# A change to a kernel

A Trainium2 kernel in Tile. Each change is traced through the code before it is run; then its result is given, and at the end why.

## The inputs

From the reference program:

~~~python
D_MODEL = 1024
BATCH = 1
SEQ = 512
DEPTH = 2
CHUNK = 64
N_A = DEPTH // 2
N_B = DEPTH - N_A
HGRN_EXPAND = 128
HGRN_HEADS = D_MODEL // 128
HGRN_FDIM = HGRN_HEADS * HGRN_EXPAND
HGRN_VDIM = D_MODEL // HGRN_HEADS
DIFF_HEADS = D_MODEL // 128
DIFF_HEAD_DIM = D_MODEL // DIFF_HEADS // 2
Q_BLOCK = 128
REL_BUCKETS = 32
REL_MAX_DIST = 128
D_FF = 4 * D_MODEL
EPS = 1e-6
NEG_INF = -1e30
kernel_name = "yoco_hgrn2_diffattn_trunk"
_drawn_inputs = setup_inputs
def setup_inputs(seed: int = 0) -> dict:
    key = jax.random.key(seed)
    ks = jax.random.split(key, 24)
    D = D_MODEL
    def w(k, shape, fan_in):
        return jax.random.normal(k, shape, jnp.float32) * fan_in ** -0.5
    def gain(k, shape):
        return 1.0 + 0.05 * jax.random.normal(k, shape, jnp.float32)
    return {
        "x": jax.random.normal(ks[0], (BATCH, SEQ, D), jnp.float32),
        "a_norm_pre": gain(ks[1], (N_A, D)),
        "a_norm_post": gain(ks[2], (N_A, D)),
        "a_w_in": w(ks[3], (N_A, D, 2 * HGRN_FDIM + 2 * D), D),
        "a_lb": 0.1 * jax.random.normal(ks[4], (N_A, HGRN_FDIM), jnp.float32),
        "a_gate_norm": gain(ks[5], (N_A, HGRN_VDIM)),
        "a_w_out": w(ks[6], (N_A, D, D), D),
        "kv_norm": gain(ks[7], (D,)),
        "w_kv": w(ks[8], (D, 2 * D), D),
        "b_norm_pre": gain(ks[9], (N_B, D)),
        "b_norm_post": gain(ks[10], (N_B, D)),
        "b_w_q": w(ks[11], (N_B, D, D), D),
        "b_lambda": 0.1 * jax.random.normal(ks[12], (N_B, 4, DIFF_HEAD_DIM), jnp.float32),
        "b_subln": gain(ks[13], (N_B, 2 * DIFF_HEAD_DIM)),
        "b_w_out": w(ks[14], (N_B, D, D), D),
        "rel_bias": 0.2 * jax.random.normal(ks[15], (REL_BUCKETS, 2 * DIFF_HEADS), jnp.float32),
        "mlp_norm_pre": gain(ks[16], (DEPTH, D)),
        "mlp_norm_post": gain(ks[17], (DEPTH, D)),
        "mlp_w_up": w(ks[18], (DEPTH, D, D_FF), D),
        "mlp_w_down": w(ks[19], (DEPTH, D_FF, D), D_FF),
    }
def setup_inputs(seed=0):
    import zlib
    import numpy as np
    out = dict(_drawn_inputs(seed))
    spreads = {}
    factors = {'b_norm_pre': 4.135}
    for name, (base, spread) in spreads.items():
        noise = np.random.default_rng([zlib.crc32(name.encode()), seed]).standard_normal(out[name].shape)
        drawn = base * np.exp(spread * noise) if base else spread * noise
        out[name] = __import__('jax').numpy.asarray(drawn.astype(out[name].dtype))
    for name, factor in factors.items():
        out[name] = (out[name] * factor).astype(out[name].dtype)
    return out
~~~

## The kernel

This version passes the check below. Parts that the changes do not touch are left out, as marked.

~~~python
import math
from contextlib import ExitStack
from itertools import chain
import concourse.bass as bass
import concourse.tile as tile
from concourse import mybir
from concourse._compat import with_exitstack
F32 = mybir.dt.float32
F32R = mybir.dt.float32r
I32 = mybir.dt.int32
U8 = mybir.dt.uint8
AF = mybir.ActivationFunctionType
ALU = mybir.AluOpType
AX = mybir.AxisListType
P = 128
D = 1024
S = 512
NH = 8
EPS = 1e-6
LAM_INIT = 0.8 - 0.6 * math.exp(-0.3 * 1)
LEVELS = (1, 2, 4, 8, 16, 32)
NB = 640
NREP = 32
CHAIN_AHEAD = 300
W_XSUM, W_XRSTD = 10.0, 6.3
W_POST, W_POST_LAST = 4.0, 3.4
W_NEW, W_NEWSUM, W_RSTD = 5.8, 9.7, 4.5
W_GATE_FIRST, W_GATE, W_LEVEL = 10.0, 5.7, 2.15
W_KEYS, W_STATE = 1.5, 0.8
W_HEAD, W_STORE = 11.7, 5.5
W_QK, W_NEXT, W_P, W_PER_TILE, W_PT = 3.6, 0.94, 5.0, 0.66, 2.5
G_APRE, G_APOST, G_KV, G_BPRE, G_BPOST = 0, 8, 16, 24, 32
G_MPRE, G_MPOST = (40, 48), (56, 64)
G_LB, G_GATE, G_SUB = 72, 80, 81
G_N = 82
class Plan:
    def __init__(self, tc):
        self.tc, self.t, self.chains, self.done = tc, 0.0, [], set()
    def spawn(self, gen, delay=0.0):
        self.chains.append([self.t + delay, None, gen])
    def until(self, *keys):
        return lambda: all(k in self.done for k in keys)
    def _step(self, c):
        try:
            r = next(c[2])
        except StopIteration:
            return False
        c[0], c[1] = (self.t, r) if callable(r) else (self.t + (r or 0.0), None)
        return True
    def run(self, main):
        m = [0.0, None, main]
        while m or self.chains:
            for c in self.chains:
                if c[0] <= self.t and (c[1] is None or c[1]()):
                    with self.tc.high_priority(offset=CHAIN_AHEAD):
                        if not self._step(c):
                            self.chains.remove(c)
                    break
            else:
                if m and m[0] <= self.t and (m[1] is None or m[1]()):
                    if not self._step(m):
                        m = None
                else:
                    ahead = [c[0] for c in self.chains + ([m] if m else []) if c[0] > self.t]
                    if not ahead:
                        raise RuntimeError("nothing can go on")
                    self.t = min(ahead)
@with_exitstack
def trunk_kernel(ctx: ExitStack, tc: tile.TileContext, x_t, w_qf, w_g, w_i, w_ao, w_k, w_q, w_v, w_bo, w_up, w_dn,
                 gains, lam_p, rel, onehot, ident_d, mask_d, out_t):
    nc = tc.nc
    PSUM = bass.MemoryType.PSUM
    cp = ctx.enter_context(tc.tile_pool(name="cp", bufs=1))
    wp = ctx.enter_context(tc.tile_pool(name="wp", bufs=1))
    pm = ctx.enter_context(tc.tile_pool(name="pm", bufs=1, space=PSUM))
    dr = ctx.enter_context(tc.tile_pool(name="dr", bufs=1, space=bass.MemoryType.DRAM))
    def mmt(name):
        return pm.tile([P, 512], F32, tag="mm", name=name, bufs=4)
    def smt(name):
        return pm.tile([P, 512], F32, tag="sm", name=name, bufs=4)
    v, a, g = nc.vector, nc.scalar, nc.gpsimd
    plan = Plan(tc)
    done, until, spawn = plan.done.add, plan.until, plan.spawn
    class pe:
        @staticmethod
        def matmul(out, lhsT, rhs, **kw):
            n, m = rhs.free_size(), lhsT.free_size()
            load = 0.107 * m / P
            plan.t += 0.0025 + (max(n / 2400, load) if lhsT.dtype == F32R else max(4 * n / 2400, 2 * load))
            nc.tensor.matmul(out, lhsT, rhs, **kw)
        @staticmethod
        def transpose(out, in_, identity):
            plan.t += 0.109
            nc.tensor.transpose(out, in_, identity)
    xhi = [cp.tile([P, 2, S], F32R, name=f"xhi{i}") for i in range(4)]
    xlo = [cp.tile([P, 2, S], F32R, name=f"xlo{i}") for i in range(4)]
    uhi = [cp.tile([P, 2, S], F32R, name=f"uhi{i}") for i in range(4)]
    ulo = [cp.tile([P, 2, S], F32R, name=f"ulo{i}") for i in range(4)]
    res = [x_t.rearrange("(k p) t -> p k t", p=P)[:, :, lo:hi] for lo, hi in ((0, 256), (256, 512))]
    gn = cp.tile([P, G_N], F32, name="gn")
    a.dma_start(gn, gains)
    ident = cp.tile([P, P], F32, name="ident")
    mask = cp.tile([P, len(LEVELS), 64], U8, name="mask")
    onesd = cp.tile([P, P], F32, name="onesd")
    v.memset(onesd, 1.0 / D)
    ones1 = cp.tile([P, P], F32, name="ones1")
    v.memset(ones1, 1.0)
    lb = cp.tile([P, NH], F32, name="lb")
    oml = cp.tile([P, NH], F32, name="oml")
    rb = cp.tile([P, S], F32, name="rb")
    rcol = cp.tile([P, 4], F32, name="rcol")
    ea = cp.tile([P, S], F32, name="ea")
    gnh = cp.tile([P, G_N], F32, name="gnh")
    v.tensor_scalar(gnh, gn, -0.5, None, op0=ALU.mult)
    epsc = cp.tile([P, 1], F32, name="epsc")
    v.memset(epsc, EPS)
    eps15 = cp.tile([P, 1], F32, name="eps15")
    v.memset(eps15, EPS ** 1.5)
    nlam = cp.tile([P, 1], F32, name="nlam")
    subg = cp.tile([P, 1], F32, name="subg")
    bias_dr = dr.tile([16, NREP, NB], F32, name="bias_dr")
    def fetch_w(src, ncols, pr, name, pieces=1):
        per = 1024 // ncols
        raw = wp.tile([P, per, ncols], F32, tag="raw", name=f"raw_{name}_{pr}", bufs=4)
        n = per // pieces
        for i in range(pieces):
            nc.sync.dma_start(raw[:, i * n:(i + 1) * n, :], src[:, per * pr + i * n:per * pr + (i + 1) * n, :])
        return raw
    def split_w(raw, gain, pr, name):
        per, ncols = raw.shape[1:]
        hi = wp.tile([P, per, ncols], F32R, tag="whi", name=f"whi_{name}_{pr}", bufs=8)
        lo = wp.tile([P, per, ncols], F32R, tag="wlo", name=f"wlo_{name}_{pr}", bufs=8)
        if gain is None:
            a.activation(hi, raw, AF.Copy)
            v.tensor_tensor(lo, raw, hi.bitcast(F32), op=ALU.subtract)
        elif gain.shape[1] == 1:
            a.activation(hi, raw, AF.Copy, scale=gain)
            v.scalar_tensor_tensor(lo, raw, gain, hi.bitcast(F32), op0=ALU.mult, op1=ALU.subtract)
        else:
            for j in range(per):
                gc = gain[:, per * pr + j:per * pr + j + 1]
                a.activation(hi[:, j, :], raw[:, j, :], AF.Copy, scale=gc)
                v.scalar_tensor_tensor(lo[:, j, :], raw[:, j, :], gc, hi[:, j, :].bitcast(F32),
                                       op0=ALU.mult, op1=ALU.subtract)
        return [(hi[:, j, :], lo[:, j, :]) for j in range(per)]
    def load_w(src, ncols, gain, name):
        out = []
        for pr in range(ncols // 128):
            out += split_w(fetch_w(src, ncols, pr, name), gain, pr, name)
        return out
    def mm3(ps, lh, ll, rh, rl, start, stop, sk=False):
        pe.matmul(ps, lh, rh, start=start, stop=False, skip_group_check=sk)
        pe.matmul(ps, lh, rl, start=False, stop=False, skip_group_check=sk)
        pe.matmul(ps, ll, rh, start=False, stop=stop, skip_group_check=sk)
    def wmm(ps, wt, kt, c0, xh, xl, lo, hi, start, stop, sk=False):
        wh, wl = wt[kt]
        j = kt % 2
        mm3(ps, wh[:, c0:c0 + P], wl[:, c0:c0 + P], xh[kt // 2][:, j, lo:hi], xl[kt // 2][:, j, lo:hi], start, stop, sk)
    def xmm(ps, wt, kt, ncols, t0, start, stop):
        wh, wl = wt[kt]
        j = kt % 2
        mm3(ps, xhi[kt // 2][:, j, t0:t0 + P], xlo[kt // 2][:, j, t0:t0 + P], wh[:, :ncols], wl[:, :ncols], start, stop)
    def rsqrt_col(ms, add, out, scale=1.0):
        n = ms.shape[1]
        x = cp.tile([P, 4], F32, tag="nx", name="nx", bufs=4)[:, :n]
        t = cp.tile([P, 4], F32, tag="nt", name="nt", bufs=4)[:, :n]
# ... lines 167 to 171 left out
        for _ in range(3):
            v.scalar_tensor_tensor(t, out, -0.5, out, op0=ALU.mult, op1=ALU.mult)
            v.tensor_tensor(t, t, x, op=ALU.mult)
            v.scalar_tensor_tensor(out, t, 1.5, out, op0=ALU.add, op1=ALU.mult)
    def mean_cols(parts, n, ones):
        ps = smt("ps_mc")[:, :n // P]
        for t in range(n // P):
            for i, sq in enumerate(parts):
                pe.matmul(ps[:, t:t + 1], sq[:, t * P:(t + 1) * P], ones[:, 0:1], start=(i == 0), stop=(i == len(parts) - 1))
        return ps
    def col(name):
        return cp.tile([P, 4], F32, tag="ny", name=name, bufs=6)
    halves = ((0, 256), (256, 512))
    def mean_rows(parts, n):
        ps = smt("ps_mr")[:, :n]
        for i, sq in enumerate(parts):
            pe.matmul(ps, onesd, sq, start=(i == 0), stop=(i == len(parts) - 1))
        return ps
    def rsqrt_rows(pool, ms, add):
        n = ms.shape[1]
        y = pool.tile([P, 256], F32, tag="ry", name="ry", bufs=2)[:, :n]
        if add is None:
            a.activation(y, ms, AF.Ln, bias=epsc)
        else:
            x = add
            v.tensor_tensor(x, ms, add, op=ALU.add)
            a.activation(y, x, AF.Ln)
        t = pool.tile([P, 256], F32, tag="rt", name="rt", bufs=1)[:, :n]
        a.activation(y, y, AF.Exp, scale=-0.5)
        if add is None:
            v.scalar_tensor_tensor(t, ms, EPS, y, op0=ALU.add, op1=ALU.mult)
        else:
            v.tensor_tensor(t, x, y, op=ALU.mult)
        v.tensor_tensor(t, t, y, op=ALU.mult)
        v.scalar_tensor_tensor(y, t, -3.0, y, op0=ALU.add, op1=ALU.mult)
        return y
    def bounds(pool, ps_list, zacc, h, gpost, eab, want, name):
        lo, hi = halves[h]
        n = hi - lo
        def tl(tag, nm, bufs):
            return pool.tile([P, 2, n], F32, tag=tag, name=f"{nm}_{name}{h}", bufs=bufs)
        xhs = [xhi[pr][:, :, lo:hi] for pr in range(4)]
        xls = [xlo[pr][:, :, lo:hi] for pr in range(4)]
        rs = []
        for pr in range(4):
            rs.append(tl("rs", f"rs{pr}", 4))
            g.dma_start(rs[pr], res[h][:, 2 * pr:2 * pr + 2, :])
        if want != "out":
            res[h] = dr.tile([P, 8, n], F32, name=f"res_{name}{h}")
        def sums(src, nm, last=None):
            acc = tl("ssum", f"ss{nm}", 2)
            for pr in range(4):
                sq = acc if pr == 0 else tl("sq", f"sq{nm}{pr}", 2)
                if pr == 3 and last:
                    for j in range(2):
                        a.activation(sq[:, j, :], src(pr, j), AF.Square)
                        last(pr, j)
                        if j == 0:
                            v.tensor_tensor(acc[:, 0, :], acc[:, 0, :], sq[:, 0, :], op=ALU.add)
                            v.tensor_tensor(acc[:, 0, :], acc[:, 0, :], acc[:, 1, :], op=ALU.add)
                    return [acc[:, 0, :], sq[:, 1, :]]
                z = src(pr, slice(0, 2))
                a.activation(sq, z, AF.Square)
                if last:
                    for j in range(2):
                        last(pr, j)
                if pr > 0:
                    v.tensor_tensor(acc, acc, sq, op=ALU.add)
            v.tensor_tensor(acc[:, 0, :], acc[:, 0, :], acc[:, 1, :], op=ALU.add)
            return [acc[:, 0, :]]
        def ps_of(pr, j):
            return ps_list[4] if h == 1 and pr == 3 and j == 1 else ps_list[pr][:, j]
        if zacc is not None:
            zs = [z[:, :, lo:hi] for z in zacc]
            def src(pr, j):
                v.tensor_tensor(zs[pr][:, j], ps_of(pr, j), zs[pr][:, j], op=ALU.add)
                return zs[pr][:, j]
        else:
            zs = [tl("z", f"z{pr}", 4) for pr in range(4)]
            def src(pr, j):
                a.activation(zs[pr][:, j], ps_of(pr, j), AF.Copy)
                return zs[pr][:, j]
        def early(pr, j):
            kt = gpost + 2 * pr + j
            if want == "out":
                a.activation(zs[pr][:, j, :], zs[pr][:, j, :], AF.Copy, scale=gnh[:, kt:kt + 1])
        parts = sums(src, "p", early if h == 1 else None)
        yield W_POST if h == 0 else W_POST_LAST
        s = rsqrt_rows(pool, mean_rows(parts, n), None if eab is None else eab[:, lo:hi])
        def new(pr, _):
            t = zs[pr]
            if h == 1 and want == "out":
                v.tensor_tensor(t, t, s.unsqueeze(1).to_broadcast([P, 2, n]), op=ALU.mult)
            else:
                for j in range(2):
                    kt = gpost + 2 * pr + j
                    v.scalar_tensor_tensor(t[:, j, :], t[:, j, :], gnh[:, kt:kt + 1], s, op0=ALU.mult, op1=ALU.mult)
            r = rs[pr]
            v.tensor_tensor(r, t, r, op=ALU.add)
            if want == "out":
                nc.sync.dma_start(out_t.rearrange("(k p) t -> p k t", p=P)[:, 2 * pr:2 * pr + 2, lo:hi], r)
                return
            a.activation(xhs[pr], r, AF.Copy)
            v.tensor_tensor(xls[pr], r, xhs[pr].bitcast(F32), op=ALU.subtract)
            g.dma_start(res[h][:, 2 * pr:2 * pr + 2, :], r)
            return r
        if want == "out":
            for pr in range(4):
                new(pr, None)
            done(("out", h))
            return
        parts = sums(new, "n")
        yield W_NEW
        done(("x", name, h))
        yield W_NEWSUM
        ms = mean_rows(parts, n)
        if want == "ea":
            a.activation(ea[:, lo:hi], ms, AF.Square, scale=math.sqrt(EPS), bias=eps15)
        else:
            s = rsqrt_rows(pool, ms, None)
            a.activation(rb[:, lo:hi], s, AF.Copy, scale=-0.5)
            yield W_RSTD
            pc = smt("ps_rc")
            for i in range(n // P):
                pe.matmul(pc[:, i:i + 1], rb[0:1, lo + i * P:lo + (i + 1) * P], ones1[0:1, 0:1], start=True, stop=True)
            v.tensor_copy(rcol[:, lo // P:hi // P], pc[:, :n // P])
        done(("r", name, h))
    def by_halves(wt, xh, xl, name, before_last=()):
        for h, (lo, hi) in enumerate(halves):
            banks = [mmt(f"{name}_h{h}_{i}") for i in range(4)]
            views = [b.rearrange("p (j t) -> p j t", j=2) for b in banks]
            if h == 1:
                views.append(smt(f"{name}_last")[:, 0:256])
            if h == 0:
                for kt in range(8):
                    if kt in dict(before_last):
                        yield dict(before_last)[kt]
                    for n in range(8):
                        wmm(views[n // 2][:, n % 2, :], wt[n // 4], kt, (n % 4) * P, xh, xl, lo, hi,
                            kt == 0 and n % 2 == 0, kt == 7, True)
                        yield 0
            else:
                for n in range(8):
                    ps = views[4] if n == 7 else views[n // 2][:, n % 2, :]
                    for kt in range(8):
                        wmm(ps, wt[n // 4], kt, (n % 4) * P, xh, xl, lo, hi, kt == 0, kt == 7)
                        yield 0
            yield views
    def out_proj(wsrc, gain, name, before_last):
        wt = [load_w(wsrc[i], 512, gain, f"{name}{i}") for i in range(2)]
        return by_halves(wt, uhi, ulo, name, before_last)
    def block(pool, proj, gpost, name, layer, want):
        h = 0
        for r in proj:
            if isinstance(r, list):
                spawn(bounds(pool, r, None, h, gpost, None, "ea", name), 0.3)
                h += 1
            else:
                yield r
        zacc = [pool.tile([P, 2, S], F32, name=f"zacc{layer}_{i}") for i in range(4)]
        def split_u(psv, uv_h, uv_l, n):
            shp = [P] + list(psv.shape[1:])
            r = pool.tile(shp, F32, tag="r", name=n, bufs=3)
            a.activation(r, psv, AF.Relu)
            v.tensor_tensor(r, r, r, op=ALU.mult)
            a.activation(uv_h, r, AF.Copy)
            v.tensor_tensor(uv_l, r, uv_h.bitcast(F32), op=ALU.subtract)
        gpre = gn[:, G_MPRE[layer]:G_MPRE[layer] + 8]
        for q in range(4):
            if q == 0:
                wt = [load_w(w_up[layer, i], 512, gpre, f"up{layer}_{i}") for i in range(2)]
                for h, (lo, hi) in enumerate(halves):
                    yield until(("x", name, h))
                    for pr in range(4):
                        ps = mmt(f"up{layer}_{h}_{pr}").rearrange("p (j t) -> p j t", j=2)
                        for j in range(2):
                            n = 2 * pr + j
                            for kt in range(8):
                                wmm(ps[:, j, :], wt[n // 4], kt, (n % 4) * P, xhi, xlo, lo, hi, kt == 0, kt == 7)
                                yield 0
                        split_u(ps, uhi[pr][:, :, lo:hi], ulo[pr][:, :, lo:hi], f"r{layer}_{h}_{pr}")
            else:
                for i in range(2):
                    wt = load_w(w_up[layer, 2 * q + i], 512, gpre, f"up{layer}_{2 * q + i}")
                    for n4 in range(4):
                        n = 4 * i + n4
                        ps = mmt(f"up{layer}_{q}_{n}")
                        for kt in range(8):
                            wmm(ps, wt, kt, n4 * P, xhi, xlo, 0, S, kt == 0, kt == 7)
                            yield 0
                        split_u(ps, uhi[n // 2][:, n % 2, :], ulo[n // 2][:, n % 2, :], f"r{layer}_{q}_{n}")
            if q < 3:
                for i in range(2):
                    wt = load_w(w_dn[layer, q, i], 512, None, f"dn{layer}_{q}_{i}")
                    pss = [mmt(f"dn{layer}_{q}_{i}_{n4}") for n4 in range(4)]
                    if i == 0:
                        order = [(kt, n4) for kt in range(8) for n4 in range(4)]
                    else:
                        order = [(kt, n4) for n4 in range(4) for kt in range(8)]
                    for kt, n4 in order:
                        wmm(pss[n4], wt, kt, n4 * P, uhi, ulo, 0, S, kt == 0, kt == 7)
                        if kt == 7:
                            n = 4 * i + n4
                            z = zacc[n // 2][:, n % 2, :]
                            if q == 0:
                                v.tensor_copy(z, pss[n4])
                            else:
                                v.tensor_tensor(z, pss[n4], z, op=ALU.add)
                        yield 0
            else:
                wt = [load_w(w_dn[layer, q, i], 512, None, f"dn{layer}_{q}_{i}") for i in range(2)]
                h = 0
                for r in by_halves(wt, uhi, ulo, f"dn{layer}"):
                    if isinstance(r, list):
                        spawn(bounds(pool, r, zacc, h, G_MPOST[layer], ea, want, f"m{layer}"), 0.3)
                        h += 1
                    else:
                        yield r
    def head_norm(pool, po, add, name):
        os = pool.tile([P, 4, P], F32, tag="os", name=f"os_{name}", bufs=2)
        ss = col("ss")
        for c in range(4):
            a.activation(os[:, c, :], po[:, c * P:(c + 1) * P], AF.Square, accum_out=ss[:, c:c + 1])
        y = col("yh")
        rsqrt_col(ss, add, y, 1.0 / P)
# ... lines 397 to 406 left out
    def store_u(h, src):
        oh = uhi[h // 2][:, h % 2, :]
        a.activation(oh, src, AF.Copy)
        v.tensor_tensor(ulo[h // 2][:, h % 2, :], src, oh.bitcast(F32), op=ALU.subtract)
    def first_loads(hp):
        gain = gn[:, G_APRE:G_APRE + 8]
        xv = x_t.rearrange("(k p) t -> p k t", p=P)
        raws, ws, w0, sq = [], [], [], []
        def fetch_x(pr, pieces=1, between=None):
            raws.append(wp.tile([P, 2, S], F32, tag="raw", name=f"raw_x{pr}", bufs=4) if pr < 2 else
                        hp.tile([P, 2, S], F32, tag="sc", name=f"raw_x{pr}", bufs=2))
            for i in range(pieces):
                n = 2 // pieces
                nc.sync.dma_start(raws[pr][:, i * n:(i + 1) * n, :], xv[:, 2 * pr + i * n:2 * pr + (i + 1) * n, :])
                if between is not None and not between:
                    between.append(fetch_w(w_qf[0], 256, 0, "qf0", 2))
# ... lines 423 to 428 left out
        maskf = hp.tile([P, len(LEVELS), 64], F32, tag="os", name="maskf", bufs=2)
        nc.sync.dma_start(maskf, mask_d)
        for pr in range(4):
# ... lines 432 to 436 left out
            sq.append(hp.tile([P, 2, S], F32, tag="vt", name=f"sqx{pr}", bufs=2) if pr < 2 else raws[pr])
# ... lines 438 to 441 left out
    def start(hp, ssum, maskf):
        lbe = cp.tile([P, NH], F32, name="lbe")
        lbz = cp.tile([P, NH], F32, name="lbz")
# ... lines 445 to 454 left out
        dg = hp.tile([P, 4, P], F32, tag="os", name="dg", bufs=2)
        v.tensor_tensor(dg, ident.unsqueeze(1).to_broadcast([P, 4, P]), rcol.unsqueeze(2).to_broadcast([P, 4, P]), op=ALU.mult)
        yield W_XRSTD
        ps = smt("ps_sp")
        pe.matmul(ps, ones1, dg.rearrange("p c t -> p (c t)"), start=True, stop=True)
        a.activation(rb, ps, AF.Copy)
        done("rb")
    def params(hp):
        lp = hp.tile([1, 256], F32, name="lp")
# ... lines 464 to 467 left out
        l2 = hp.tile([1, 2], F32, name="l2")
        v.tensor_reduce(l2, pr_, axis=AX.X, op=ALU.add)
        a.activation(l2, l2, AF.Exp)
        l1 = hp.tile([1, 1], F32, name="l1")
        v.tensor_tensor(l1, l2[:, 0:1], l2[:, 1:2], op=ALU.subtract)
        v.tensor_scalar(l1, l1, LAM_INIT, -1.0, op0=ALU.add, op1=ALU.mult)
        onesr = hp.tile([1, P], F32, name="onesr")
        v.memset(onesr, 1.0)
        yield 40.0
        psl = smt("psl")
        pe.matmul(psl[:, 0:1], onesr, l1, start=True, stop=True)
        v.tensor_copy(nlam, psl[:, 0:1])
        v.tensor_scalar(subg, gn[:, G_SUB:G_SUB + 1], 1.0 - LAM_INIT, None, op0=ALU.mult)
        relt = hp.tile([32, 16], F32, name="relt")
        a.dma_start(relt, rel)
        oht = hp.tile([32, NB], F32, name="oht")
        a.dma_start(oht, onehot)
        bw = hp.tile([16, NB], F32, name="bw")
        for c0, c1 in ((0, 512), (512, NB)):
            psb = smt(f"psb{c0}")
            pe.matmul(psb[:16, :c1 - c0], relt, oht[:, c0:c1], start=True, stop=True)
            v.tensor_copy(bw[:, c0:c1], psb[:16, :c1 - c0])
        nc.gpsimd.dma_start(bias_dr, bw.unsqueeze(1).to_broadcast([16, NREP, NB]))
        done("par")
    def hgrn(hp, w0):
        apre = gn[:, G_APRE:G_APRE + 8]
        def gate(ps, tag, name):
            z = hp.tile([P, S], F32, tag=tag, name=f"{tag}_{name}", bufs=4 if tag == "g" else 2)
            e = hp.tile([P, S], F32, tag="ek" if tag == "k" else "e", name=f"e{tag}_{name}", bufs=2 if tag == "k" else 1)
            v.tensor_tensor(z, ps, rb, op=ALU.mult)
            a.activation(e, z, AF.Sigmoid)
            return z, e
        def head(h, pss):
            if h < 2:
                yield until("rb")
            kk, tf = gate(pss[1], "k", h)
            a.activation(kk, kk, AF.Sigmoid, scale=-1.0)
            v.tensor_scalar(tf, tf, oml[:, h:h + 1], lb[:, h:h + 1], op0=ALU.mult, op1=ALU.add)
            qq, sg = gate(pss[0], "q", h)
            qc = hp.tile([P, 4, 192], F32, tag="qc", name=f"qc{h}", bufs=2)
# ... lines 508 to 515 left out
            sc = hp.tile([P, 896], F32, tag="sc", name=f"sc{h}", bufs=2)
            scd = sc[:, 0:512].rearrange("p (c t) -> p c t", c=4)
            def between(li, s, to, ps):
                m, n = to.shape[0], to.shape[1]
                v.copy_predicated(to.rearrange("p c (b two s) -> p c b two s", two=2, s=s)[:, :, :, 1, :],
                                  mask[:m, li, :].rearrange("p (b s) -> p b s", s=s).unsqueeze(1)
                                  .to_broadcast([m, n, P // (2 * s), s]),
                                  ps.rearrange("p c (b s) -> p c b s", s=s))
# ... lines 524 to 528 left out
            tt_ = hp.tile([P, S], F32, tag="tt", name=f"tt{h}", bufs=2)
# ... lines 530 to 570 left out
            st = hp.tile([P, 3, P], F32, tag="st", name=f"st{h}", bufs=2)
# ... lines 572 to 590 left out
        for p in range(4):
# ... lines 592 to 612 left out
            vt = vts[p] = hp.tile([P, 4, 256], F32, tag="vt", name=f"vt{p}", bufs=2)
# ... lines 614 to 627 left out
    def values(ps, wv, t2):
        for j in range(2):
            for kt in range(8):
                xmm(ps[:, j, :], wv, kt, 256, (2 * t2 + j) * P, kt == 0, kt == 7)
                yield 0
    def keep_values(vt, ps, t2):
        for j in range(2):
            tt = 2 * t2 + j
            a.activation(vt[:, tt, :], ps[:, j, :], AF.Copy, scale=rcol[:, tt:tt + 1])
# ... lines 637 to 642 left out
        for t2, (lo, hi) in enumerate(halves):
# ... lines 644 to 651 left out
    def attention(ap, f):
        top, low = slice(0, 64), slice(64, P)
        def slots(h):
            i = (0, 1, 2, 0, 1, 2, 1, 2)[h]
            if i == 2:
                return [ap.tile([P, S], F32R, tag=f"kq{n}", name=f"kq{n}_{h}", bufs=1) for n in range(5)]
            u = [t[2 + i][:, j, :] for t in (uhi, ulo) for j in range(2)]
            return u + [ap.tile([P, S], F32R, tag=f"kq5{i}", name=f"kq5_{h}", bufs=1)]
        def keep_k(ks, ps):
            t = ap.tile([P, S], F32, tag="kf", name="kf", bufs=2)
            v.tensor_tensor(t, ps, rb, op=ALU.mult)
            for k, own, other in ((ks[0], top, low), (ks[1], low, top)):
                a.activation(k[own], t[own], AF.Copy)
                v.tensor_tensor(k[other], t[own], k[own].bitcast(F32), op=ALU.subtract)
        def keep_q(qs, ql, ps):
            t = ap.tile([P, S], F32, tag="kf", name="qf", bufs=2)
            v.scalar_tensor_tensor(t, ps, 0.125, rb, op0=ALU.mult, op1=ALU.mult)
            for q, own, other in ((qs[0], top, low), (qs[1], low, top)):
                a.activation(q[own], t[own], AF.Copy)
                v.tensor_tensor(ql[own], t[own], q[own].bitcast(F32), op=ALU.subtract)
                a.activation(q[other], t[own], AF.Copy)
        def unit(h, qi, kq, vt, bt, po, mx):
# ... lines 674 to 688 left out
            for m, ps in enumerate(pss):
                l = ap.tile([P, nk], F32, tag=f"lg{m}_{qi}", name=f"l{h}_{qi}_{m}", bufs=1)
# ... lines 691 to 704 left out
            at = ap.tile([P, S], F32, tag="at", name=f"at{h}_{qi}", bufs=2)
# ... lines 706 to 721 left out
        def attend(h, kq, vt):
            bt = ap.tile([P, 2, S], F32, tag="bt", name=f"bt{h}", bufs=2)
            for r in range(0, P, NREP):
                src = bass.AP(bias_dr.tensor, bias_dr.offset + 2 * h * NREP * NB + 127 - r,
                              [[NB - 1, NREP], [NREP * NB, 2], [1, S]])
                nc.sync.dma_start(bt[r:r + NREP], src)
            g.memset(bt[0:64, :, 448:512], -1e30)
            po = smt(f"ao{h}")
            mx = ap.tile([P, 4, 8], F32, tag="mx", name=f"mx{h}", bufs=2)
            for qi in range(4):
                spawn(unit(h, qi, kq, vt, bt, po, mx), W_QK)
        for hq in range(4):
            vt = ap.tile([P, 4, 256], F32, tag="vt", name=f"av{hq}", bufs=2)
# ... lines 735 to 764 left out
    def main():
        with tc.tile_pool(name="hg", bufs=1) as hp:
# ... lines 767 to 779 left out
        with tc.tile_pool(name="mlp0", bufs=1, reuse_waits="tile") as mp:
# ... lines 781 to 786 left out
        with tc.tile_pool(name="at", bufs=1, reuse_waits="tile") as ap:
# ... lines 788 to 793 left out
        with tc.tile_pool(name="mlp1", bufs=1, reuse_waits="tile") as mp:
            yield from block(mp, chain([r], proj), G_BPOST, "bo", 1, "out")
            yield until(("out", 0), ("out", 1))
    with tc.manual_schedule(engines={mybir.EngineType.PE}):
        plan.run(main())
def _bucket_onehot(np):
    half, exact, far = 16, 8, 128
    relpos = np.arange(NB) - 511
    n = np.abs(relpos)
    nf = np.maximum(n, 1).astype(np.float32)
    large = exact + (np.log(nf / np.float32(exact)) / np.float32(math.log(far / exact)) * np.float32(half - exact)).astype(np.int32)
    b = np.where(relpos > 0, half, 0) + np.where(n < exact, n, np.minimum(large, half - 1))
    oh = np.zeros((32, NB), np.float32)
    oh[b, np.arange(NB)] = 1.0
    return oh
def _layout(i):
    import numpy as np
    i = {k: np.asarray(w) for k, w in i.items()}
    def blocks(w, ncols):
        k, n = w.shape
        return np.ascontiguousarray(w.reshape(k // P, P, n // ncols, ncols).transpose(2, 1, 0, 3))
    win = i["a_w_in"][0]
    qf = np.stack([win[:, c:c + D].reshape(D, NH, P) for c in (0, D)], axis=2)
    cols = lambda w: w.reshape(-1, P).T
    up, dn = i["mlp_w_up"], i["mlp_w_down"]
    li = np.arange(64)
    mask = np.zeros((P, len(LEVELS), 64), np.float32)
    for n, s in enumerate(LEVELS):
        t = (li // s) * 2 * s + s + li % s
        k = np.arange(P)[:, None]
        mask[:, n, :] = ((k // (2 * s)) == (t // (2 * s))) & ((k // s) % 2 == 0)
    gains = np.concatenate([cols(w) for w in (
        i["a_norm_pre"][0], i["a_norm_post"][0], i["kv_norm"], i["b_norm_pre"][0], i["b_norm_post"][0],
        i["mlp_norm_pre"][0], i["mlp_norm_pre"][1], i["mlp_norm_post"][0], i["mlp_norm_post"][1],
        i["a_lb"][0], i["a_gate_norm"][0], i["b_subln"][0])], axis=1)
    return {
        "x_t": np.ascontiguousarray(i["x"][0].T),
        "w_qf": blocks(qf.reshape(D, NH * 2 * P), 256),
        "w_g": blocks(win[:, 3 * D:4 * D], 256),
        "w_i": blocks(win[:, 2 * D:3 * D], 256),
        "w_ao": blocks(i["a_w_out"][0], 512),
        "w_k": blocks(i["w_kv"][:, :D], 256),
        "w_q": blocks(i["b_w_q"][0], 256),
        "w_v": blocks(i["w_kv"][:, D:], 256),
        "w_bo": blocks(i["b_w_out"][0], 512),
        "w_up": np.stack([blocks(up[n], 512) for n in range(2)]),
        "w_dn": np.stack([np.stack([blocks(dn[n, q * D:(q + 1) * D], 512) for q in range(4)]) for n in range(2)]),
        "gains": np.ascontiguousarray(gains),
        "lam_p": np.ascontiguousarray(i["b_lambda"].reshape(1, 256)),
        "rel": np.ascontiguousarray(i["rel_bias"]),
        "onehot": _bucket_onehot(np),
        "ident": np.eye(P, dtype=np.float32),
        "mask": mask,
    }
def kernel(**inputs):
    import numpy as _np
    import concourse.bacc as _bacc
    import concourse.tile as _tile
    from concourse import mybir as _mybir
    from concourse.bass_utils import run_bass_kernel_spmd as _run
    arrays = {f"in_{k}_dram": w for k, w in _layout(inputs).items()}
    nc = _bacc.Bacc("TRN2", target_bir_lowering=False, num_devices=1)
    args = [nc.dram_tensor(n, w.shape, _mybir.dt.from_np(w.dtype), kind="ExternalInput").ap() for n, w in arrays.items()]
    args.append(nc.dram_tensor("out_0_dram", (D, S), _mybir.dt.float32, kind="ExternalOutput").ap())
    with _tile.TileContext(nc) as tc:
        trunk_kernel(tc, *args)
    r = _run(nc, [arrays], core_ids=[0])
    return _np.ascontiguousarray(r.results[0]["out_0_dram"].T).reshape(1, S, D)
~~~

## The check

Each version is built for the chip and then run in the instruction-level simulator with its race detector on. The run must end, and the outputs must be finite and agree with the reference within bounds. A version can fail by a data race, a semaphore race, a deadlock, NaN or inf, wrong values, a read of memory that it has not written, or a refusal by the build. The simulator fills memory that was never written with NaN and refuses most reads of bytes that still belong to an earlier tile. Tile gives a tile its slot at its first write; tiles of one tag take their slots in the order in which the code first writes them, while other ready work may be reordered; a deadlock over slots is found when the kernel is built. The race detector takes semaphore waits and drains, with what follows from them, as order. Queue order serves between TensorE's matmuls and transposes, except in the row-tile case below; on another engine it does not order a compute instruction's write after an earlier compute instruction's read, whatever the distance. It also counts as data races, when nothing orders them, two engines on one PSUM bank and 32-partition quadrant, reads included; two matmuls from different row tiles of one tiling mode into one bank and quadrant; and two Pool instructions in which different Q7 cores both read or both write the same 16 partitions, the cores being counted from each operand's start partition. A wait on an engine's compute instruction covers its earlier compute instructions. Most reads of SBUF or PSUM bytes last written under another tensor's name are refused, padding included.

## Change 1, to the kernel above

~~~diff
--- before.py
+++ after.py
@@ -66,7 +66,7 @@
                         raise RuntimeError("nothing can go on")
                     self.t = min(ahead)
 @with_exitstack
-def trunk_kernel(ctx: ExitStack, tc: tile.TileContext, x_t, w_qf, w_g, w_i, w_ao, w_k, w_q, w_v, w_bo, w_up, w_dn,
+def trunk_kernel(ctx: ExitStack, tc: tile.TileContext, x_t, w_qf, w_g, w_i, w_ao, w_k, w_q, w_v, w_bo, w_up, w_us, w_dn,
                  gains, lam_p, rel, onehot, ident_d, mask_d, out_t):
     nc = tc.nc
     PSUM = bass.MemoryType.PSUM
@@ -128,8 +128,8 @@
         return raw
     def split_w(raw, gain, pr, name):
         per, ncols = raw.shape[1:]
-        hi = wp.tile([P, per, ncols], F32R, tag="whi", name=f"whi_{name}_{pr}", bufs=8)
-        lo = wp.tile([P, per, ncols], F32R, tag="wlo", name=f"wlo_{name}_{pr}", bufs=8)
+        hi = wp.tile([P, per, ncols], F32R, tag="whi", name=f"whi_{name}_{pr}", bufs=6)
+        lo = wp.tile([P, per, ncols], F32R, tag="wlo", name=f"wlo_{name}_{pr}", bufs=6)
         if gain is None:
             a.activation(hi, raw, AF.Copy)
             v.tensor_tensor(lo, raw, hi.bitcast(F32), op=ALU.subtract)
@@ -205,16 +205,16 @@
         v.tensor_tensor(t, t, y, op=ALU.mult)
         v.scalar_tensor_tensor(y, t, -3.0, y, op0=ALU.add, op1=ALU.mult)
         return y
-    def bounds(pool, ps_list, zacc, h, gpost, eab, want, name):
+    def bounds(pool, ps_list, zacc, h, gpost, eab, want, name, gpre=None):
         lo, hi = halves[h]
         n = hi - lo
         def tl(tag, nm, bufs):
             return pool.tile([P, 2, n], F32, tag=tag, name=f"{nm}_{name}{h}", bufs=bufs)
         xhs = [xhi[pr][:, :, lo:hi] for pr in range(4)]
         xls = [xlo[pr][:, :, lo:hi] for pr in range(4)]
-        rs = []
+        rst = pool.tile([P, 8, n], F32, tag="big", name=f"rs_{name}{h}", bufs=3)
+        rs = [rst[:, 2 * pr:2 * pr + 2, :] for pr in range(4)]
         for pr in range(4):
-            rs.append(tl("rs", f"rs{pr}", 4))
             g.dma_start(rs[pr], res[h][:, 2 * pr:2 * pr + 2, :])
         if want != "out":
             res[h] = dr.tile([P, 8, n], F32, name=f"res_{name}{h}")
@@ -241,13 +241,12 @@
             return [acc[:, 0, :]]
         def ps_of(pr, j):
             return ps_list[4] if h == 1 and pr == 3 and j == 1 else ps_list[pr][:, j]
-        if zacc is not None:
-            zs = [z[:, :, lo:hi] for z in zacc]
+        zs = [zacc[:, 2 * pr:2 * pr + 2, lo:hi] for pr in range(4)]
+        if gpre is None:
             def src(pr, j):
                 v.tensor_tensor(zs[pr][:, j], ps_of(pr, j), zs[pr][:, j], op=ALU.add)
                 return zs[pr][:, j]
         else:
-            zs = [tl("z", f"z{pr}", 4) for pr in range(4)]
             def src(pr, j):
                 a.activation(zs[pr][:, j], ps_of(pr, j), AF.Copy)
                 return zs[pr][:, j]
@@ -271,8 +270,12 @@
             if want == "out":
                 nc.sync.dma_start(out_t.rearrange("(k p) t -> p k t", p=P)[:, 2 * pr:2 * pr + 2, lo:hi], r)
                 return
-            a.activation(xhs[pr], r, AF.Copy)
-            v.tensor_tensor(xls[pr], r, xhs[pr].bitcast(F32), op=ALU.subtract)
+            if gpre is not None:
+                for j in range(2):
+                    a.activation(t[:, j, :], r[:, j, :], AF.Copy, scale=gpre[:, 2 * pr + j:2 * pr + j + 1])
+            x = r if gpre is None else t
+            a.activation(xhs[pr], x, AF.Copy)
+            v.tensor_tensor(xls[pr], x, xhs[pr].bitcast(F32), op=ALU.subtract)
             g.dma_start(res[h][:, 2 * pr:2 * pr + 2, :], r)
             return r
         if want == "out":
@@ -321,25 +324,96 @@
         wt = [load_w(wsrc[i], 512, gain, f"{name}{i}") for i in range(2)]
         return by_halves(wt, uhi, ulo, name, before_last)
     def block(pool, proj, gpost, name, layer, want):
+        gpre = gn[:, G_MPRE[layer]:G_MPRE[layer] + 8]
+        zacc = pool.tile([P, 8, S], F32, name=f"zacc{layer}")
         h = 0
         for r in proj:
             if isinstance(r, list):
-                spawn(bounds(pool, r, None, h, gpost, None, "ea", name), 0.3)
+                spawn(bounds(pool, r, zacc, h, gpost, None, "ea", name, gpre), 0.3)
                 h += 1
             else:
                 yield r
-        zacc = [pool.tile([P, 2, S], F32, name=f"zacc{layer}_{i}") for i in range(4)]
-        def split_u(psv, uv_h, uv_l, n):
-            shp = [P] + list(psv.shape[1:])
-            r = pool.tile(shp, F32, tag="r", name=n, bufs=3)
-            a.activation(r, psv, AF.Relu)
-            v.tensor_tensor(r, r, r, op=ALU.mult)
-            a.activation(uv_h, r, AF.Copy)
-            v.tensor_tensor(uv_l, r, uv_h.bitcast(F32), op=ALU.subtract)
-        gpre = gn[:, G_MPRE[layer]:G_MPRE[layer] + 8]
+        def split_u(ps, pr, lo, hi, n):
+            r = pool.tile([P, 2, S], F32, tag="r", name=n, bufs=2)[:, :, 0:hi - lo]
+            a.activation(r, ps, AF.Relu)
+            keep_u(r, pr, lo, hi)
+        def keep_u(r, pr, lo, hi):
+            a.activation(r, r, AF.Square)
+            a.activation(uhi[pr][:, :, lo:hi], r, AF.Copy)
+            v.tensor_tensor(ulo[pr][:, :, lo:hi], r, uhi[pr][:, :, lo:hi].bitcast(F32), op=ALU.subtract)
+        zb = zacc.rearrange("p (r j) t -> p r j t", j=2)
+        b11, b12, b21, b22 = [zb[:, :, j, lo:hi] for j in range(2) for lo, hi in halves]
+        def xpart(j, n):
+            lo, hi = halves[n]
+            return [(xhi[r][:, j, lo:hi], xlo[r][:, j, lo:hi]) for r in range(4)]
+        def sums_x():
+            parts = []
+            for n, (out, in0, in1) in enumerate(((b11, b11, b12), (b12, b22, b12), (b22, b11, b22), (b21, b22, b21))):
+                if n < 2:
+                    v.tensor_tensor(out, in0, in1, op=ALU.subtract)
+                else:
+                    v.scalar_tensor_tensor(out, in0, -1.0, in1, op0=ALU.mult, op1=ALU.subtract)
+                if n < 3:
+                    t = pool.tile([P, 2, 4, 256], F32R, tag="big", name=f"t{layer}_{n}", bufs=3)
+                    a.activation(t[:, 0], out, AF.Copy)
+                    v.tensor_tensor(t[:, 1], out, t[:, 0].bitcast(F32), op=ALU.subtract)
+                    parts.append([(t[:, 0, r, :], t[:, 1, r, :]) for r in range(4)])
+                else:
+                    for r, (th, tl_) in enumerate(xpart(0, 1)):
+                        a.activation(th, out[:, r, :], AF.Copy)
+                        v.tensor_tensor(tl_, out[:, r, :], th.bitcast(F32), op=ALU.subtract)
+                    parts.append(xpart(0, 1))
+            return parts
+        def split_b(raw, name):
+            n = raw.shape[1]
+            hi = wp.tile([P, 2, 512], F32R, tag="whi", name=f"whi_{name}", bufs=6)[:, 0:n, :]
+            lo = wp.tile([P, 2, 512], F32R, tag="wlo", name=f"wlo_{name}", bufs=6)[:, 0:n, :]
+            a.activation(hi, raw, AF.Copy)
+            v.tensor_tensor(lo, raw, hi.bitcast(F32), op=ALU.subtract)
+            return [(hi[:, i, :], lo[:, i, :]) for i in range(n)]
+        def up_pair(q, p, ts):
+            nm = f"{layer}_{q}_{p}"
+            ra, rb_ = [wp.tile([P, 2, 512], F32, tag="raw", name=f"raw_us{i}_{nm}", bufs=4) for i in range(2)]
+            nc.sync.dma_start(ra, w_us[layer, q - 1, p, :, 0:2, :])
+            nc.sync.dma_start(rb_, w_us[layer, q - 1, p, :, 2:4, :])
+            a11, a22 = split_b(ra, f"a{nm}")
+            v.tensor_tensor(ra[:, 1, :], ra[:, 1, :], rb_[:, 0, :], op=ALU.add)
+            v.tensor_tensor(rb_[:, 0, :], rb_[:, 0, :], ra[:, 0, :], op=ALU.add)
+            v.tensor_tensor(ra[:, 0, :], ra[:, 0, :], ra[:, 1, :], op=ALU.add)
+            s2, s1 = split_b(ra, f"s{nm}")
+            a12, = split_b(rb_[:, 1:2, :], f"b{nm}")
+            v.tensor_tensor(rb_[:, 1, :], rb_[:, 1, :], ra[:, 0, :], op=ALU.add)
+            s3, s4 = split_b(rb_, f"t{nm}")
+            px, py, pz = mmt(f"ux{nm}")[:, 0:256], smt(f"uy{nm}")[:, 0:256], smt(f"uz{nm}")[:, 0:256]
+            r = pool.tile([P, 2, S], F32, tag="r", name=f"r{nm}", bufs=2)
+            def prod(ps, w, b, first):
+                for k in range(4):
+                    mm3(ps, w[0][:, k * P:(k + 1) * P], w[1][:, k * P:(k + 1) * P], *b[k], first and k == 0, k == 3, True)
+                    yield 0
+            def keep(ps, name):
+                t = pool.tile([P, 256], F32, tag="ev", name=f"{name}{nm}", bufs=4)
+                a.activation(t, ps, AF.Copy)
+                return t
+            yield from prod(px, a11, xpart(0, 0), True)
+            p1 = keep(px, "p1")
+            yield from prod(pz, s1, ts[0], True)
+            p5 = keep(pz, "p5")
+            yield from prod(px, s2, ts[2], False)
+            u2 = keep(px, "u2")
+            yield from prod(py, a12, xpart(1, 0), True)
+            v.tensor_tensor(r[:, 0, 0:256], py, p1, op=ALU.add)
+            yield from prod(px, s3, ts[1], False)
+            v.tensor_tensor(r[:, 1, 256:512], px, p5, op=ALU.add)
+            yield from prod(pz, s4, xpart(1, 1), False)
+            v.tensor_tensor(r[:, 0, 256:512], pz, u2, op=ALU.add)
+            a.activation(r[:, 0, :], r[:, 0, :], AF.Relu)
+            a.activation(r[:, 1, 256:512], r[:, 1, 256:512], AF.Relu, scale=-1.0)
+            yield from prod(px, a22, ts[3], False)
+            a.activation(r[:, 1, 0:256], px, AF.Relu, scale=-1.0)
+            keep_u(r, p, 0, S)
         for q in range(4):
             if q == 0:
-                wt = [load_w(w_up[layer, i], 512, gpre, f"up{layer}_{i}") for i in range(2)]
+                wt = [load_w(w_up[layer, i], 512, None, f"up{layer}_{i}") for i in range(2)]
                 for h, (lo, hi) in enumerate(halves):
                     yield until(("x", name, h))
                     for pr in range(4):
@@ -349,17 +423,11 @@
                             for kt in range(8):
                                 wmm(ps[:, j, :], wt[n // 4], kt, (n % 4) * P, xhi, xlo, lo, hi, kt == 0, kt == 7)
                                 yield 0
-                        split_u(ps, uhi[pr][:, :, lo:hi], ulo[pr][:, :, lo:hi], f"r{layer}_{h}_{pr}")
+                        split_u(ps, pr, lo, hi, f"r{layer}_{h}_{pr}")
+                ts = sums_x()
             else:
-                for i in range(2):
-                    wt = load_w(w_up[layer, 2 * q + i], 512, gpre, f"up{layer}_{2 * q + i}")
-                    for n4 in range(4):
-                        n = 4 * i + n4
-                        ps = mmt(f"up{layer}_{q}_{n}")
-                        for kt in range(8):
-                            wmm(ps, wt, kt, n4 * P, xhi, xlo, 0, S, kt == 0, kt == 7)
-                            yield 0
-                        split_u(ps, uhi[n // 2][:, n % 2, :], ulo[n // 2][:, n % 2, :], f"r{layer}_{q}_{n}")
+                for p in range(4):
+                    yield from up_pair(q, p, ts)
             if q < 3:
                 for i in range(2):
                     wt = load_w(w_dn[layer, q, i], 512, None, f"dn{layer}_{q}_{i}")
@@ -372,7 +440,7 @@
                         wmm(pss[n4], wt, kt, n4 * P, uhi, ulo, 0, S, kt == 0, kt == 7)
                         if kt == 7:
                             n = 4 * i + n4
-                            z = zacc[n // 2][:, n % 2, :]
+                            z = zacc[:, n, :]
                             if q == 0:
                                 v.tensor_copy(z, pss[n4])
                             else:
@@ -812,6 +880,10 @@
     def blocks(w, ncols):
         k, n = w.shape
         return np.ascontiguousarray(w.reshape(k // P, P, n // ncols, ncols).transpose(2, 1, 0, 3))
+    def quads(w):
+        w = w.reshape(4, 2, P, 3, 4, 2, P).transpose(3, 4, 2, 5, 1, 0, 6)
+        w = np.stack([w[:, :, :, i, j] for i, j in ((0, 0), (1, 1), (1, 0), (0, 1))], axis=3)
+        return np.ascontiguousarray(w.reshape(3, 4, P, 4, 512))
     win = i["a_w_in"][0]
     qf = np.stack([win[:, c:c + D].reshape(D, NH, P) for c in (0, D)], axis=2)
     cols = lambda w: w.reshape(-1, P).T
@@ -836,7 +908,8 @@
         "w_q": blocks(i["b_w_q"][0], 256),
         "w_v": blocks(i["w_kv"][:, D:], 256),
         "w_bo": blocks(i["b_w_out"][0], 512),
-        "w_up": np.stack([blocks(up[n], 512) for n in range(2)]),
+        "w_up": np.stack([blocks(up[n][:, :D], 512) for n in range(2)]),
+        "w_us": np.stack([quads(up[n][:, D:]) for n in range(2)]),
         "w_dn": np.stack([np.stack([blocks(dn[n, q * D:(q + 1) * D], 512) for q in range(4)]) for n in range(2)]),
         "gains": np.ascontiguousarray(gains),
         "lam_p": np.ascontiguousarray(i["b_lambda"].reshape(1, 256)),
~~~

### Trace

1. The diff, in order.
- Signature: `w_us` is inserted between `w_up` and `w_dn`.
- `split_w`: tags `whi` and `wlo` in pool `wp` go from `bufs=8` to `bufs=6`.
- `bounds`: new `gpre`; four `rs` tiles become one `rst` [P,8,256], tag `big`, bufs 3; `zs` are now views of one `zacc`.
- `new`: scales by `gpre` into `t` and splits `t` into `xhi`/`xlo`.
- `block`: `zacc` [P,8,S] is created first; `keep_u`, `sums_x`, `split_b` and `up_pair` replace the plain up projection for q = 1 to 3. New tags are `big` and `ev`; PSUM tags are `mm` and `sm`.
- q = 0: gain `None` in `load_w`, a `split_u` call with new arguments, then `ts = sums_x()`.
- Down projection: `z = zacc[:, n, :]`.
- `_layout`: `quads`, a narrower `w_up`, new `w_us`.

2. Arguments. The dict order is `w_up`, `w_us`, `w_dn`, and `kernel` builds `args` in dict order, so the signature agrees. `blocks(up[n][:, :D], 512)` gives 2 blocks, indexed by `w_up[layer, i]`, i = 0, 1. `w_us[layer, q - 1, p]` spans 2×3×4 with [P,4,512] inside, matching the reshape.

3. Is the algebra right, given that every weight combination uses `ALU.add`? `quads` orders axes (q, p, P, out j, K j, r, col), so the blocks are A11, A22, A21, A12. Then s1 = A21+A22, s3 = A21+A11, s2 = A11+A21+A22, s4 = A12+s2.
`sums_x` gives ts0 = B11-B12, ts1 = B22-B12, ts2 = -(ts0)-B22, ts3 = -(ts2)-B21.
- `py + p1` = A12·B21 + A11·B11, which is C11.
- `px` after s3 is -A21·B11 - A22(B11-B12+B22). Adding p5 leaves -A21·B12 - A22·B22, which is -C22, and Relu with `scale=-1.0` restores the sign.
- `pz + u2` reduces to A11·B12 + A12·B22, which is C12.
- The last `px` is -A21·B11 - A22·B21, which is -C21, again with `scale=-1.0`.
The identities hold.

4. Do the sources hold the right values? `new` writes `t` as the new x times `gpre` for all four `pr`, before `done(("x", name, h))`. `sums_x` follows both `until` gates, so all of `zacc` is written under its own name. B12's old `xhi` places are overwritten by ts3; q = 1 to 3 read only `xpart(0, 0)`, `xpart(1, 0)`, `xpart(1, 1)` and ts3. Later `q == 0`'s `v.tensor_copy(z, pss[n4])` overwrites `zacc`, after the T values were copied out in program order, and Tile tracks that dependence.

5. PSUM. `px`, `py`, `pz` are 256-column views of separate bank tiles. The first product has `start` at k = 0; later products into `px` and `pz` use start False, and their columns already have their bits set. The Trainium skill states that a matmul without `first_mm` accumulates where the bit is set, which is the wanted sum. Each VectorE add reads one PSUM operand plus SBUF. No GpSimd instruction touches PSUM here.

6. Tag `big`, bufs 3. First writes per layer: rs h0, rs h1, t0, t1, t2, then rs h0, rs h1 of the closing `bounds`. With three slots, t1 needs the first rs released; its readers, among them the residual store and the sums, do not depend on t1. The closing rs needs t0 released, whose last matmul is in `up_pair(3, 3, ts)`, ahead of the q = 3 down projection. No cycle.

7. Space in the MLP pool. Removed: rs 8 KiB, z 8 KiB, r 6 KiB. Added: big 24 KiB, r 8 KiB, ev 4 KiB; `zacc` stays 16 KiB. That is +14 KiB, while `wp` loses 4 slots of 4 KiB, so -16 KiB. The total there shrinks.

8. Can six slots of `whi` carry the 512-column weights? `load_w(src, 512, ...)` runs `range(ncols // 128)`, four trips, each making one `whi` and one `wlo` tile of [P,2,512]. `out_proj` does `wt = [load_w(wsrc[i], 512, gain, f"{name}{i}") for i in range(2)]`: 8 `whi` and 8 `wlo`, numbered here W0 to W7 (W0 to W3 in wt[0], W4 to W7 in wt[1]). Slots are given at first write in code order, so W0 to W5 take the six slots. W6 must wait for the release of an earlier tile, at best one of W0 to W5, once any tiles from before have gone.

9. Who reads them? In `by_halves`, h = 0 runs `for kt in range(8)` with `for n in range(8)` inside.
- Trip kt = 0: n = 0 to 3 read W0, n = 4 to 7 read W4.
- Trip kt = 2: W1 and W5.
- Trip kt = 4, n = 4: `wt[1]` entry 4, in W6.
But h = 1 runs `for n in range(8)` with kt inside, and n = 0, kt = 0 reads W0 again; n = 4 reads W4. So none of W0 to W5 is released until h = 1 has issued its reads: W0 last at n = 3, kt = 1.

10. Can TensorE reach h = 1 first? The body runs under `tc.manual_schedule(engines={mybir.EngineType.PE})`, so its matmuls keep the traced order, and h = 1 follows all of h = 0. The h = 0, kt = 4, n = 4 matmul needs W6; W6's ACT write needs a slot; the earliest slot needs W0's reads in h = 1; those are behind the waiting matmul. The cycle is closed. With 8 slots W0 to W7 all fit.

11. Does another place escape? At `q == 0`, `wt` again holds two `load_w` results, and both halves read both: at h = 0, n = 4, kt = 4 needs W6, while W0 is read again at h = 1. The q = 3 down projection goes through `by_halves` in the same way. Nothing printed reloads these weights between halves. `up_pair` itself, with four `whi` tiles, would fit, and so would the q < 3 down projections, with four tiles each.

12. Weighing. The algebra, layout, PSUM and `big` rotation close. The six-slot limit against eight live weight tiles is a slot cycle on every schedule, met first at the first `out_proj` or at latest at `q == 0` of the first block, whose loads are printed. The calls to `out_proj` lie in omitted lines, but `block` at q = 0 alone suffices. The build is expected to find a deadlock over slots before anything runs.

Verdict before the run: it deadlocks (chance of passing: 3 in 100).

### Result

The version deadlocked.

~~~text
DeadlockException: Deadlock detected!
Tile whi_ao1_2_2655 (needed by I-2657, InstActivation from kernel.py::137) is waiting for a slot of tag 'whi' of pool 'wp' (bufs=6); all of that tag's slots are held by whi_ao0_0_2619, whi_ao0_1_2625, whi_ao0_2_2631, whi_ao0_3_2637, whi_ao1_0_2643, whi_ao1_1_2649.
Tile raw_up0_0_2_3250 (needed by I-3251, InstDMACopy from kernel.py::127) is waiting for a slot of tag 'raw' of pool 'wp' (bufs=4); all of that tag's slots are held by raw_ao1_2_2653, raw_ao1_3_2659, raw_up0_0_0_3238, raw_up0_0_1_3244.
If the tiles on a line above must be live at the same time, raise bufs= for their tag or give some of them another tag.
  line 931, in kernel: with _tile.TileContext(nc) as tc:
~~~

## Trying a fix

Steps 8 to 11 found this fault. The message's first line is that cycle: `whi_ao1_2_2655`, step 8's W6, finds all six `whi` slots held by the `ao0` tiles 0 to 3 and the `ao1` tiles 0 and 1. The `raw_up0_0_2_3250` line follows from it.

~~~diff
--- before.py
+++ after.py
@@ -129,6 +129,6 @@
     def split_w(raw, gain, pr, name):
         per, ncols = raw.shape[1:]
-        hi = wp.tile([P, per, ncols], F32R, tag="whi", name=f"whi_{name}_{pr}", bufs=6)
-        lo = wp.tile([P, per, ncols], F32R, tag="wlo", name=f"wlo_{name}_{pr}", bufs=6)
+        hi = wp.tile([P, per, ncols], F32R, tag="whi", name=f"whi_{name}_{pr}", bufs=8)
+        lo = wp.tile([P, per, ncols], F32R, tag="wlo", name=f"wlo_{name}_{pr}", bufs=8)
         if gain is None:
             a.activation(hi, raw, AF.Copy)
@@ -367,6 +367,6 @@
         def split_b(raw, name):
             n = raw.shape[1]
-            hi = wp.tile([P, 2, 512], F32R, tag="whi", name=f"whi_{name}", bufs=6)[:, 0:n, :]
-            lo = wp.tile([P, 2, 512], F32R, tag="wlo", name=f"wlo_{name}", bufs=6)[:, 0:n, :]
+            hi = wp.tile([P, 2, 512], F32R, tag="whi", name=f"whi_{name}", bufs=8)[:, 0:n, :]
+            lo = wp.tile([P, 2, 512], F32R, tag="wlo", name=f"wlo_{name}", bufs=8)[:, 0:n, :]
             a.activation(hi, raw, AF.Copy)
             v.tensor_tensor(lo, raw, hi.bitcast(F32), op=ALU.subtract)
~~~

Eight slots of each tag hold all eight tiles that both halves read, so the cycle is gone. The risk is space: `wp` returns to 80 KiB, `cp` takes about 71, and the MLP pool now takes 63, some 214 KiB in all, above the nominal 208. Yet the printed tiles of `hg` already come to about 62 KiB beside the same pools in the passing version, if `params` draws on that pool, as is likely. That makes a fit more likely than not. Chance of passing: 57 in 100.

The patched version was refused by the build.

~~~text
ValueError: Not enough space for pool "mlp0" with 69.625 kb per partition, max_allocated=0 in MemoryType.SB. There was 56.5625 kb per partition left
  Pool allocated at kernel.py:848
  line 932, in kernel: trunk_kernel(tc, *args)
~~~

### A second try, on top of the first

The slot cycle is gone, and a space shortage now shows: the first patch fell short. `mlp0` needs 69.625 KiB and 56.5625 are left. The body's tiles there take zacc 16, `big` 24, `r` 8, `ev` 4, `ssum` 4, `sq` 4, `ry` 2 and `rt` 1, 63 together; the other 6.625 are likely those of `params`. The eight weight slots and the three T tiles are needed, so at least 13.0625 must go elsewhere. `r` has the size of a `raw` slot and can use that tag, 8 less. `p1`, `p5` and `u2` can wait in the quadrants of `r` to which they are added, so `ev` goes, 4 less. Each `sq` is read before the next is written, so one slot serves, 2 less. The total falls by 14 to 55.625.

~~~diff
--- before.py
+++ after.py
@@ -222,5 +222,5 @@
             acc = tl("ssum", f"ss{nm}", 2)
             for pr in range(4):
-                sq = acc if pr == 0 else tl("sq", f"sq{nm}{pr}", 2)
+                sq = acc if pr == 0 else tl("sq", f"sq{nm}{pr}", 1)
                 if pr == 3 and last:
                     for j in range(2):
@@ -335,5 +335,5 @@
                 yield r
         def split_u(ps, pr, lo, hi, n):
-            r = pool.tile([P, 2, S], F32, tag="r", name=n, bufs=2)[:, :, 0:hi - lo]
+            r = wp.tile([P, 2, S], F32, tag="raw", name=n, bufs=4)[:, :, 0:hi - lo]
             a.activation(r, ps, AF.Relu)
             keep_u(r, pr, lo, hi)
@@ -386,19 +386,18 @@
             s3, s4 = split_b(rb_, f"t{nm}")
             px, py, pz = mmt(f"ux{nm}")[:, 0:256], smt(f"uy{nm}")[:, 0:256], smt(f"uz{nm}")[:, 0:256]
-            r = pool.tile([P, 2, S], F32, tag="r", name=f"r{nm}", bufs=2)
+            r = wp.tile([P, 2, S], F32, tag="raw", name=f"r{nm}", bufs=4)
             def prod(ps, w, b, first):
                 for k in range(4):
                     mm3(ps, w[0][:, k * P:(k + 1) * P], w[1][:, k * P:(k + 1) * P], *b[k], first and k == 0, k == 3, True)
                     yield 0
-            def keep(ps, name):
-                t = pool.tile([P, 256], F32, tag="ev", name=f"{name}{nm}", bufs=4)
+            def keep(ps, t):
                 a.activation(t, ps, AF.Copy)
                 return t
             yield from prod(px, a11, xpart(0, 0), True)
-            p1 = keep(px, "p1")
+            p1 = keep(px, r[:, 0, 0:256])
             yield from prod(pz, s1, ts[0], True)
-            p5 = keep(pz, "p5")
+            p5 = keep(pz, r[:, 1, 256:512])
             yield from prod(px, s2, ts[2], False)
-            u2 = keep(px, "u2")
+            u2 = keep(px, r[:, 0, 256:512])
             yield from prod(py, a12, xpart(1, 0), True)
             v.tensor_tensor(r[:, 0, 0:256], py, p1, op=ALU.add)
~~~

`mlp0` should take 55.625 KiB of 56.5625, and `mlp1` less; `wp` does not grow. In `raw` the order is two weight tiles, then `r`, and every use of each is traced before the next tile of the tag, so four slots close no cycle. The adds in place touch the same elements. What remains is the algebra at run time, the partial sums kept open in PSUM, and races that no run has yet reached. Chance of passing: 80 in 100.

The patched version passed the check.

The runs confirm that eight weight slots end the cycle and the 14 KiB cut makes `mlp0` fit; the patched version was not run on a chip. It cures both faults, keeping the algebra, but leaves `sq` one slot and shares `raw` with weight fetches; none of the three cuts was tested alone. Try 1's "if `params` draws on that pool" guessed at left-out lines: 6.625 KiB over the body's 63 point to `mlp0`. "every use of each is traced before the next tile" is false: `rb_` is fetched before `ra` is split. Both are used up in the traced order before `r` is written, so four slots still close no cycle.

## Why change 1 failed

A tag needs as many slots as it has tiles that must be live together. A slot's release may not wait on an instruction that the fixed TensorE order puts behind the waiting one. The slot rule comes from the message and the count from the code; `bufs=8` had protected the same loops.

The runs showed a second rule: a pool has to fit beside the pools that stay open. The 16 KiB taken from `wp` had hidden the larger MLP pool. With eight slots back, that room had to be found elsewhere; the patch cut slots inside the pool and moved `r` to slots that `wp` already has.

On a chip. The build stops while the instructions are being ordered, so no program exists and nothing reaches a chip.

The trace in hindsight. Steps 8 to 10 decided it and hold. The count in step 7 holds too, but its shrinking total rested on the six slots: with eight, the 14 KiB that it found added were too much. Step 12 put the failure "at the first `out_proj` or at latest at `q == 0`"; the message settles the first. The call itself lies in left-out lines. The failing version did not run; the algebra of step 3, the PSUM use of step 5 and the `big` rotation of step 6 passed the check in the patched version.

To carry over. When a change lowers `bufs` of a tag, count the tiles of that tag that every remaining caller keeps live, here two `load_w` calls of four tiles each read again in a second half under a fixed PE order. Then see whether the space it freed is already spent elsewhere, for restoring the slots needs it back.
